# A change to a kernel

A Trainium2 kernel in raw Bass. Each change is traced through the code before it is run; then its result is given, and at the end why.

## The inputs

From the reference program:

~~~python
D_MODEL = 1024
BATCH = 1
SEQ = 1024
DEPTH = 1
DEC_BATCH = 1
DEC_SEQ = 32
PAST_LEN = 2048
CHUNK = 64
Q_BLOCK = 128
EPS = 1e-6
SB_HEADS = 8
SB_DIM = 64
SB_W = SB_HEADS * SB_DIM
MLA_HEADS = 8
MLA_NOPE = 64
MLA_ROPE = 32
MLA_V = 64
Q_RANK = 384
KV_RANK = 256
ROPE_THETA = 10000.0
MLA_W = MLA_HEADS * MLA_V
MIX_W = SB_W + MLA_W
SPLITS = (SB_W, 2 * SB_W, 3 * SB_W, 3 * SB_W + Q_RANK, 3 * SB_W + Q_RANK + KV_RANK)
IN_COLS = 3 * SB_W + Q_RANK + KV_RANK + MLA_ROPE
N_GROUPS = 4
EXP_PER_GROUP = 8
N_EXPERTS = N_GROUPS * EXP_PER_GROUP
TOP_K = 2
D_EXPERT = 256
kernel_name = 'streaming_hybrid_sb_mla_hmoe'
_drawn_inputs = setup_inputs
def setup_inputs(seed: int = 0) -> dict:
    key = jax.random.key(seed)
    ks = iter(jax.random.split(key, 48))
    f32 = jnp.float32
    def nrm(shape, scale=1.0):
        return jax.random.normal(next(ks), shape, f32) * scale
    def gain(n):
        return 1.0 + nrm((DEPTH, n), 0.05)
    D = D_MODEL
    return {
        'x_prompt': nrm((BATCH, SEQ, D)),
        'x_sample': nrm((DEC_BATCH, DEC_SEQ, D)),
        'cache_sb_k': nrm((DEPTH, DEC_BATCH, PAST_LEN, SB_HEADS, SB_DIM)),
        'cache_sb_v': nrm((DEPTH, DEC_BATCH, PAST_LEN, SB_HEADS, SB_DIM)),
        'cache_mla_ckv': nrm((DEPTH, DEC_BATCH, PAST_LEN, KV_RANK)),
        'cache_mla_kpe': nrm((DEPTH, DEC_BATCH, PAST_LEN, MLA_ROPE)),
        'c_prompt': nrm((BATCH, D)),
        'c_sample': nrm((DEC_BATCH, D)),
        'w_ada': nrm((DEPTH, D, 6 * D), 0.5 * D ** -0.5),
        'b_ada': nrm((DEPTH, 6 * D), 0.02),
        'g_mix': gain(D),
        'w_in': nrm((DEPTH, D, IN_COLS), D ** -0.5),
        'g_sb_q': gain(SB_DIM),
        'g_sb_k': gain(SB_DIM),
        'g_qa': gain(Q_RANK),
        'w_qb': nrm((DEPTH, Q_RANK, MLA_HEADS * (MLA_NOPE + MLA_ROPE)), Q_RANK ** -0.5),
        'g_kva': gain(KV_RANK),
        'w_kvb': nrm((DEPTH, KV_RANK, MLA_HEADS * (MLA_NOPE + MLA_V)), KV_RANK ** -0.5),
        'g_mq_nope': gain(MLA_NOPE),
        'g_mk_nope': gain(MLA_NOPE),
        'g_mq_pe': gain(MLA_ROPE),
        'g_mk_pe': gain(MLA_ROPE),
        'w_out': nrm((DEPTH, MIX_W, D), MIX_W ** -0.5),
        'g_ffn': gain(D),
        'w_rg': nrm((DEPTH, D, N_GROUPS), D ** -0.5),
        'b_rg': nrm((DEPTH, N_GROUPS), 0.01),
        'w_re': nrm((DEPTH, D, N_EXPERTS), D ** -0.5),
        'b_re': nrm((DEPTH, N_EXPERTS), 0.01),
        'w_gate': nrm((DEPTH, N_EXPERTS, D, D_EXPERT), D ** -0.5),
        'w_up': nrm((DEPTH, N_EXPERTS, D, D_EXPERT), D ** -0.5),
        'w_down': nrm((DEPTH, N_EXPERTS, D_EXPERT, D), D_EXPERT ** -0.5),
    }
def setup_inputs(seed=0):
    import zlib
    import numpy as np
    out = dict(_drawn_inputs(seed))
    spreads = {}
    factors = {'cache_sb_k': 5.928,
     'cache_mla_ckv': 5.691,
     'cache_mla_kpe': 8.0,
     'g_sb_q': 8.0,
     'g_qa': 8.0,
     'w_qb': 2.675,
     'g_mq_nope': 8.0,
     'g_mk_nope': 8.0,
     'g_mq_pe': 8.0,
     'g_ffn': 3.109,
     'b_rg': 8.0,
     'b_re': 8.0}
    for name, (base, spread) in spreads.items():
        noise = np.random.default_rng([zlib.crc32(name.encode()), seed]).standard_normal(out[name].shape)
        drawn = base * np.exp(spread * noise) if base else spread * noise
        out[name] = __import__('jax').numpy.asarray(drawn.astype(out[name].dtype))
    for name, factor in factors.items():
        out[name] = (out[name] * factor).astype(out[name].dtype)
    return out
~~~

## The kernel

This version passes the check below. Parts that the changes do not touch are left out, as marked.

~~~python
from contextlib import ExitStack
import numpy as np
import concourse.bass as bass
from concourse import mybir
F32 = mybir.dt.float32
BF16 = mybir.dt.bfloat16
U32 = mybir.dt.uint32
I32 = mybir.dt.int32
ALU = mybir.AluOpType
ACT = mybir.ActivationFunctionType
AX = mybir.AxisListType
P = 128
D = 1024
KD = D // P
SEQ, DEC, PAST = 1024, 32, 2048
PT = SEQ // P
NT = PT + 1
TOK = SEQ + DEC
# ... lines 19 to 26 left out
NG, EPG, NE, DE = 4, 8, 32, 256
SB_SCALE = SBD ** -0.5
MLA_SCALE = MK ** -0.5
PTILES = PAST // P
# ... lines 31 to 36 stand in the diff
               ("g_mk_pe", ROPE), ("g_kva", KR), ("g_qa", QR), ("b_rg", NG), ("b_re", NE)):
    ROWS[_n] = (_at, _at + _w)
    _at += _w
ROWW = _at
W_IN_PARTS = ((3 * SBW, INC), (0, SBW), (SBW, 2 * SBW), (2 * SBW, 3 * SBW))
VEC = {"b_ada": (0, 48), "g_mix": (48, 56), "g_ffn": (56, 64), "c_prompt": (64, 72), "c_sample": (72, 80)}
class Steps:
    def __init__(self, engine, sem):
        self.engine, self.sem, self.base, self.n, self.total = engine, sem, 0, 0, 0
    def __call__(self, ins):
        ins.then_inc(self.sem, 1)
        self.n += 1
        self.engine.wait_ge(self.sem, self.base + self.n)
    def enter(self, turn, per):
        self.base, self.n, self.per = self.total + turn * per, 0, per
    def leave(self, turns):
        assert self.n == self.per, (self.n, self.per)
        self.total += turns * self.per
        self.base, self.n = self.total, 0
    def straight(self):
        self.total += self.n
        self.base, self.n = self.total, 0
class Memory:
    def __init__(self, nc, stack):
        self.nc, self.stack = nc, stack
    def sb(self, name, shape, dt=F32):
        t = self.stack.enter_context(self.nc.sbuf_tensor(name, shape, dt))
        return t
    def ps(self, name, shape, dt=F32):
        return self.stack.enter_context(self.nc.psum_tensor(name, shape, dt))
    def sems(self, names):
        made = [self.nc.alloc_semaphore(n) for n in names.split()]
        USED.extend(made)
        return made
# ... lines 71 to 75 left out
def phase_a(nc, io, g):
    with ExitStack() as stack:
# ... lines 78 to 83 left out
        sig = m.sb("sig", [P, 16])
# ... lines 85 to 102 left out
        def _(sp):
# ... lines 104 to 118 left out
        def _(pool):
            step = Steps(pool, pool_step)
            step(nc.gpsimd.memset(g.ident[:], 0.0))
            step(nc.gpsimd.affine_select(out=g.ident[:], in_=g.ident[:], compare_op=ALU.not_equal, fill=1.0,
                                         base=0, pattern=[[-1, P]], channel_multiplier=1))
# ... lines 124 to 212 left out
def phase_b(nc, io, g):
    with ExitStack() as stack:
        m = Memory(nc, stack)
        x, x_in = g.x, g.x_in
        hT = m.sb("b_hT", [P, KD, P])
# ... lines 218 to 235 left out
        TA, TB, X = (m.ps(n, [P, 512]) for n in ("b_TA", "b_TB", "b_X"))
# ... lines 237 to 245 left out
        row = {n: g.rows[:, a:b] for n, (a, b) in ROWS.items()}
# ... lines 247 to 250 left out
        def tiles(engine, body, steps=None):
# ... lines 252 to 279 left out
            def body(i):
                T = width(i)
                if not last(i):
                    sp.wait_ge(ht_mm, i + 1)
                    if last(i + 1):
                        sp.dma_start(x[0:DEC, :], io["x_sample"]).then_inc(x_in, 16)
                    else:
                        sp.dma_start(x[:], io["x_prompt"][bass.ds((i + 1) * P, P), :]).then_inc(x_in, 16)
                sp.wait_ge(kpe_done, i + 1)
                sp.dma_start(out("o_ckv", i), ckv[0:T, :]).then_inc(st_ckv, 16)
                sp.dma_start(out("o_kpe", i), kpe[0:T, ROPE:2 * ROPE]).then_inc(st_kpe, 16)
                if not (isinstance(i, int) and i == 0):
                    queries_out(i - 1)
                sp.wait_ge(qk_norm, i + 1)
                sp.dma_start(out("o_k", i), qk[0:T, SBH:, :].rearrange("p h d -> p (h d)")).then_inc(st_k, 16)
                sp.wait_ge(v_evac, i + 1)
                sp.dma_start(out("o_v", i), g.v_sb[0:T, i, :]).then_inc(st_v, 16)
# ... lines 297 to 303 left out
            def transposes(dst, src, w, n, T, sem, wait):
                for s, v in wait:
                    pe.wait_ge(s, v)
                for j in range(n):
                    end = nc.tensor.transpose(dst[0:w, j * P:j * P + T], src(j), g.ident[0:T, 0:T])
                end.then_inc(sem, 1)
# ... lines 310 to 648 left out
        S, M = (m.ps(n, [P, 512]) for n in ("c_S", "c_M"))
# ... lines 650 to 662 left out
        def tiles(engine, parts, steps=None, per=0):
            def step(j, b):
                for lag, part in parts:
                    if not isinstance(j, int) or 0 <= 2 * j + b - lag < PTILES:
                        part(j * 2 + (b - lag), (b - lag) % 2, j + (b - lag) // 2)
# ... lines 668 to 680 left out
        def later(t, than=0):
            return not isinstance(t, int) or t > than
# ... lines 683 to 700 left out
            def body(t, b, n):
                rows = bass.ds(t * P, P)
                if later(t, 1):
                    sp.wait_ge(t1b, t - 1)
                sp.dma_start(cc[:, b], io["cache_mla_ckv"][rows, :]).then_inc(cc_in[b], 16)
                if later(t, 1):
                    sp.wait_ge(kn_done, t - 1)
                sp.dma_start(pc[:, b], io["cache_mla_kpe"][rows, :]).then_inc(pc_in[b], 16)
                sp.dma_start(v_s[:, bass.ds(t, 1), :], io["cache_sb_v"][rows, :].unsqueeze(1)).then_inc(v_in, 16)
                if later(t, 1):
                    sp.wait_ge(sum_mm, t - 1)
                sp.dma_start(wa[:, b], w_ada[:, :, bass.ds(8 * ACOLS + t * ACOLS, ACOLS)]).then_inc(wa_in[b], 16)
                if later(t, 1):
                    sp.wait_ge(t1a, t - 1)
                sp.dma_start(kc[:, b], io["cache_sb_k"][rows, :]).then_inc(kc_in[b], 16)
# ... lines 716 to 985 left out
            def shares(a):
                nc.vector.tensor_tensor(z[:, a, :], stick[:, a, 1:], stick[:, a, 0:SKEYS], ALU.subtract
                                        ).then_inc(prob, 1)
# ... lines 989 to 1037 left out
def phase_e(nc, io, g):
    with ExitStack() as stack:
# ... lines 1040 to 1092 left out
        def _(pool):
# ... lines 1094 to 1105 left out
            def scale(n):
                t, p = UNITS[n]
                W = (t + 1) * P
# ... lines 1109 to 1189 left out
            def products(n):
                t, p = UNITS[n]
                pe.wait_ge(ts_out, before(n + 1))
                pe.wait_ge(dv_done, t + 1)
                if n:
                    pe.wait_ge(os_out, n)
                product(n, OS, uT, g.v_sb).then_inc(pvs_mm, 1)
                pe.wait_ge(tm_out, before(n + 1))
                if n:
                    pe.wait_ge(om_out, n)
                product(n, OM, wT, g.v_m).then_inc(pvm_mm, 1)
# ... lines 1201 to 1263 left out
        def _(dve):
# ... lines 1265 to 1283 left out
            def shares(n):
                dve.wait_ge(exp_done, 2 * n + 2)
                if n >= 2:
                    dve.wait_ge(scaled, 2 * n - 2)
                nc.vector.reciprocal(sm[:, n % 2, 4:6], sm[:, n % 2, 2:4]).then_inc(rec_done, 1)
# ... lines 1289 to 1302 left out
def phase_fr(nc, io, g):
    with ExitStack() as stack:
# ... lines 1305 to 1308 left out
        rows = m.sb("f_rows", [P, 3, 2, D])
# ... lines 1310 to 1323 left out
        idx = m.sb("f_idx", [P, NE])
        rev = m.sb("f_rev", [P, NE])
        first_row = m.sb("f_first_row", [P, NE])
        lg = m.sb("f_lg", [P, NG + NE])
        top = m.sb("f_top", [P, 2, 6])
        eq = m.sb("f_eq", [P, NE])
        og = m.sb("f_og", [P, NG])
        ex = m.sb("f_ex", [P, 2, NG])
        masked = m.sb("f_masked", [P, NE])
        pick = m.sb("f_pick", [P, 2, 2, NE])
        both = m.sb("f_both", [P, 2, NE])
        cum = m.sb("f_cum", [P, NT + 1, NE])
        at = m.sb("f_at", [P, 2])
        dest = m.sb("f_dest", [P, 2, 2], U32)
# ... lines 1338 to 1344 stand in the diff
        K = m.ps("f_K", [P, 512])
        w_in = m.sems("f_w_in0 f_w_in1")
        x_in = m.sems("f_x_in0 f_x_in1")
        st_x2 = m.sems("f_st_x0 f_st_x1")
# ... lines 1349 to 1358 stand in the diff
            i = ORDER[n]
            return i, DEC if i == PT else P, int(i == PT)
        SPREADS = [(rows[:, 0, 0, :], g.modT[:, 16:24, 0]), (rows[:, 1, 0, :], g.scale_m[:, :, 0]),
                   (rows[:, 2, 0, :], g.modT[:, 24:32, 0]), (rows[:, 0, 1, :], g.modT[:, 16:24, 1]),
                   (rows[:, 1, 1, :], g.scale_m[:, :, 1]), (rows[:, 2, 1, :], g.modT[:, 24:32, 1]),
                   (g.gate_m[:, 0, :], g.modT[:, 40:48, 0]), (g.gate_m[:, 1, :], g.modT[:, 40:48, 1])]
        BANKS = [C[0], C[1], B]
        @block.sync
        def _(sp):
            w_out = io["w_out"].rearrange("(k p) n -> p k n", p=P)
            def rows_in(n):
                i, T, side = tile(n)
                if n >= 2:
                    sp.wait_ge(x2_done, n - 1)
                src = io["x_sample"] if side else io["x_prompt"][i * P:(i + 1) * P, :]
                sp.dma_start(xr[0:T, n % 2], src).then_inc(x_in[n % 2], 16)
            sp.dma_start(o[:], g.o_dram[SEQ:TOK, :]).then_inc(o_in, 16)
# ... lines 1376 to 1381 left out
            sp.wait_ge(pad_done, 1)
            sp.dma_start(g.list_dram.rearrange("(p n) o -> p n o", p=P), pad[:]).then_inc(z_out, 16)
            sp.wait_ge(z0, 1)
            sp.dma_start(io["y"][TOK:TOK + 112, :], zero[0:112]).then_inc(zero_in, 16)
            sp.dma_start(io["y"][TOK + 112:TOK + P, :], zero[112:P]).then_inc(zero_in, 16)
            for n in range(NT):
                i, T, side = tile(n)
# ... lines 1389 to 1401 left out
        def _(pool):
# ... lines 1403 to 1409 left out
            for n in range(NT):
                i, T, side = tile(n)
                pool.wait_ge(dest_done, n + 1)
                for k in range(2):
                    nc.gpsimd.indirect_dma_start(
                        out=g.list_dram[:, :],
                        out_offset=bass.IndirectOffsetOnAxis(ap=dest[0:T, n % 2, k:k + 1], axis=0),
# ... lines 1417 to 1420 left out
        def _(pe):
            def spread(s):
                _, col = SPREADS[s]
# ... lines 1424 to 1435 left out
            def project(n, c, ks):
                i, T, side = tile(n)
# ... lines 1438 to 1441 left out
            def sample_projected(n):
                pe.wait_ge(oT_done, 1)
                for k in range(KD):
                    for j in range(4):
                        r = j * DEC
                        end = nc.tensor.matmul(C[n % 2][r:r + DEC, 0:256], lhsT=oT[:, k, :],
                                               rhs=wo[:, k, j * 256:(j + 1) * 256], start=k == 0, stop=k == KD - 1,
                                               tile_position=(0, r))
                return end
            def turned(n):
                i, T, side = tile(n)
# ... lines 1453 to 1461 left out
            def routed(n):
                i, T, side = tile(n)
# ... lines 1464 to 1472 left out
            def ranked(n):
                i, T, side = tile(n)
                pe.wait_ge(both_done, n + 1)
                if n:
                    pe.wait_ge(dest_done, n)
# ... lines 1478 to 1480 left out
                nc.tensor.matmul(K[0:T, 0:NE], lhsT=g.ones[:, 0:T], rhs=cum[:, n, :], start=False, stop=True
                                 ).then_inc(rank_mm, 1)
# ... lines 1483 to 1487 left out
            for n in range(NT + 2):
                if n < NT:
                    i, T, side = tile(n)
# ... lines 1491 to 1506 left out
                if 1 <= n <= NT:
                    turned(n - 1)
                if n < NT and not side:
                    project(n, 1, range(4, KD)).then_inc(pr_mm, 1)
                if 1 <= n <= NT:
# ... lines 1512 to 1519 stand in the diff
                act.wait_ge(row_mm, s + 1)
                nc.scalar.activation(SPREADS[s][0], BANKS[s % 3][:], ACT.Copy).then_inc(row_act, 1)
            def sample_out():
                act.wait_ge(oT_mm, 1)
                nc.scalar.activation(oT[:], K[:, 0:KD * DEC].rearrange("p (k t) -> p k t", t=DEC), ACT.Copy
                                     ).then_inc(oT_done, 1)
            def h2_out(n):
                i, T, side = tile(n)
# ... lines 1528 to 1530 left out
                else:
                    act.wait_ge(zero_in, 32)
                nc.scalar.activation(h2T[:, :, 0:T], B[:].rearrange("p (k t) -> p k t", t=P)[:, :, 0:T], ACT.Copy
                                     ).then_inc(h2T_done, 1)
            def norm(n):
                i, T, side = tile(n)
# ... lines 1537 to 1544 left out
            def exponents(n):
                i, T, side = tile(n)
# ... lines 1547 to 1566 left out
        def _(dve):
# ... lines 1568 to 1572 left out
            def constants():
                dve.wait_ge(pool_step, 1)
                step(V.tensor_scalar(rown[:], rown[:], P - 1, None, ALU.bitwise_and))
                step(V.tensor_scalar(rowf[:], rown[:], float(PAD), None, ALU.add))
                step(V.memset(pad[:].bitcast(F32), 0.0))
                V.tensor_copy(pad[:, :, 0], rowf[:]).then_inc(pad_done, 1)
                dve.wait_ge(pool_step, 4)
                step(V.tensor_copy(idx[:], i32[:]))
                step(V.tensor_scalar(rev[:], idx[:], -1.0, float(NE), ALU.mult, ALU.add))
# ... lines 1582 to 1587 stand in the diff
                dve.wait_ge(pr_mm, n + 1)
                if n >= 2:
                    dve.wait_ge(st_x2[b], 16 * (n // 2))
                if side:
# ... lines 1592 to 1598 left out
                V.tensor_tensor(x2[0:T, b], x2[0:T, b], xr[0:T, b], ALU.add).then_inc(x2_done, 1)
            def normed(n):
                i, T, side = tile(n)
# ... lines 1602 to 1609 left out
                V.tensor_tensor(h2[0:T], h2[0:T], rows[0:T, 2, side, :], ALU.add).then_inc(h2_done, 1)
# ... lines 1611 to 1615 left out
            def picked(n):
                i, T, side = tile(n)
# ... lines 1618 to 1621 left out
                V.tensor_tensor(lg[0:T], R[0:T, 0:NG + NE], bias[0:T], ALU.add).then_inc(lg_done, 1)
# ... lines 1623 to 1635 left out
                V.tensor_reduce(top[0:T, b, 4:5], masked[0:T], AX.X, ALU.max).then_inc(diff, 1)
# ... lines 1637 to 1641 left out
                V.tensor_tensor(cum[0:T, n + 1, :], cum[0:T, n, :], both[0:T, b], ALU.add).then_inc(both_done, 1)
            def placed(n):
                i, T, side = tile(n)
# ... lines 1645 to 1651 left out
                dve.wait_ge(rank_mm, n + 1)
# ... lines 1653 to 1657 left out
                V.tensor_copy(dest[0:T, b, :], at[0:T]).then_inc(dest_done, 1)
# ... lines 1659 to 1663 left out
            for n in range(NT + 2):
# ... lines 1665 to 1668 left out
                    normed(n)
                if 1 <= n <= NT:
                    picked(n - 1)
# ... lines 1672 to 1792 stand in the diff
                sp.wait_ge(l_free, n + 1)
                load_gate_up(nc, io, g, sp, e, 0, l_w)
# ... lines 1795 to 1912 stand in the diff
                dve.wait_ge(l_sig, n + 1)
# ... lines 1914 to 1926 stand in the diff
INPUTS = ("x_prompt", "x_sample", "cache_sb_k", "cache_sb_v", "cache_mla_ckv", "cache_mla_kpe", "c_prompt",
          "c_sample", "w_ada", "b_ada", "g_mix", "w_in", "g_sb_q", "g_sb_k", "g_qa", "w_qb", "g_kva", "w_kvb",
          "g_mq_nope", "g_mk_nope", "g_mq_pe", "g_mk_pe", "w_out", "g_ffn", "w_rg", "b_rg", "w_re", "b_re",
          "w_gate", "w_up", "w_down")
def program(nc, io):
    USED.clear()
    g = Shared()
    with ExitStack() as stack:
# ... lines 1935 to 1939 left out
        g.list_dram = nc.dram_tensor("list_dram", [NE * REGION, 2], U32, kind="Internal").ap()
        g.qm_dram = nc.dram_tensor("qm_dram", [MH, MK, TOK], F32, kind="Internal").ap()
        g.ident = m.sb("ident", [P, P])
# ... lines 1943 to 1946 left out
        g.ones = m.sb("ones", [P, P])
        g.eps = m.sb("eps", [P, 1])
        g.rows = m.sb("rows", [P, ROWW])
# ... lines 1950 to 1956 left out
        g.w_in_loaded = m.sems("w_lat_loaded w_q_loaded w_k_loaded w_v_loaded")
        g.w_qb_loaded, g.w_kvb_loaded, g.rope_loaded = m.sems("w_qb_loaded w_kvb_loaded rope_loaded")
        with ExitStack() as keys:
# ... lines 1960 to 1965 left out
            with ExitStack() as weights:
# ... lines 1967 to 1971 left out
                g.x_in, = m.sems("x_in")
# ... lines 1973 to 1975 left out
            mixed = ExitStack()
            g.oT = mixed.enter_context(nc.sbuf_tensor("oT", [P, KD, SEQ], F32, side="right"))
            phase_e(nc, io, g)
# ... lines 1979 to 1999 stand in the diff
    pos = np.zeros(NT * P, np.float32)
    pos[:SEQ] = np.arange(SEQ)
    pos[SEQ:TOK] = PAST + np.arange(DEC)
# ... lines 2003 to 2014 left out
    arrays, io = {}, {}
# ... lines 2016 to 2019 left out
        io[name] = nc.dram_tensor(name, a.shape, mybir.dt.from_np(a.dtype), kind="ExternalInput").ap()
# ... lines 2021 to 2026 left out
    for name, shape, _ in outs:
        io[name] = nc.dram_tensor(name, shape, F32, kind="ExternalOutput").ap()
# ... lines 2029 to 2033 left out
        np.asarray(r.results[0][name]).reshape(shape) for name, _, shape in outs)
~~~

## The check

Each version is built for the chip and then run in the instruction-level simulator with its race detector on. The run must end, and the outputs must be finite and agree with the reference within bounds. A version can fail by a data race, a semaphore race, a deadlock, NaN or inf, wrong values, a read of memory that it has not written, or a refusal by the build. The simulator fills memory that was never written with NaN and refuses most reads of bytes that still belong to an earlier tile.

## Change 1, to the kernel above

~~~diff
--- before.py
+++ after.py
@@ -31,6 +31,7 @@
 SKEYS = PAST + DEC
 REGION = 9 * P
 PAD = TOK
+FIXED, SINGLE = 2, 20
 ROWS = {}
 _at = 0
 for _n, _w in (("g_sb_q", SBD), ("g_sb_k", SBD), ("g_mq_nope", NOPE), ("g_mk_nope", NOPE), ("g_mq_pe", ROPE),
@@ -1338,7 +1339,16 @@
         soft = m.sb("f_soft", [P, 2, 3])
         pair = m.sb("f_pair", [P, NT, 2, 2], U32)
         count = m.sb("f_count", [P, NE])
-        cmax = m.sb("f_cmax", [P, 1])
+        cmax = m.sb("f_cmax", [1, 1])
+        key = m.sb("f_key", [P, NE])
+        own = m.sb("f_own", [NE, 1])
+        rank = m.sb("f_rank", [NE, 1])
+        free = m.sb("f_free", [NE, 1])
+        base = m.sb("f_base", [NE, 1])
+        spot = m.sb("f_spot", [NE, NE])
+        keyi = m.sb("f_keyi", [1, NE], I32)
+        orderf = m.sb("f_orderf", [1, NE])
+        taken = m.sb("f_taken", [1, NE])
         C = [m.ps(f"f_C{b}", [P, D]) for b in range(2)]
         B = m.ps("f_B", [P, D])
         R = m.ps("f_R", [P, 512])
@@ -1349,10 +1359,10 @@
         listed = m.sems("f_listed0 f_listed1")
         (r_in, o_in, z0, z_out, row_mm, row_act, row_dve, oT_mm, oT_done, pr_mm, x2_done, ssq, rms, h2_done,
          h2T_mm, h2T_done, rt_mm, lg_done, diff, soft_done, both_done, rank_mm, dest_done, st_h2, dve_step,
-         pool_step, pad_done, zero_in) = m.sems(
+         pool_step, pad_done, zero_in, sorted_done) = m.sems(
             "f_r_in f_o_in f_z0 f_z_out f_row_mm f_row_act f_row_dve f_oT_mm f_oT_done f_pr_mm f_x2_done f_ssq "
             "f_rms f_h2_done f_h2T_mm f_h2T_done f_rt_mm f_lg_done f_diff f_soft_done f_both_done f_rank_mm "
-            "f_dest_done f_st_h2 f_dve_step f_pool_step f_pad_done f_zero_in")
+            "f_dest_done f_st_h2 f_dve_step f_pool_step f_pad_done f_zero_in f_sorted_done")
         block = stack.enter_context(nc.Block())
         bias = g.rows[:, ROWS["b_rg"][0]:ROWS["b_re"][1]]
         def tile(n):
@@ -1512,8 +1522,10 @@
                     routed(n - 1)
                 if n >= 2:
                     ranked(n - 2)
-            pe.wait_ge(dest_done, NT)
-            nc.tensor.matmul(K[:, 0:NE], lhsT=g.ones[:], rhs=cum[:, NT, :], start=True, stop=True).then_inc(rank_mm, 1)
+            nc.tensor.matmul(R[:, 2 * NE:3 * NE], lhsT=g.ones[:], rhs=cum[:, NT, :], start=True, stop=True
+                             ).then_inc(rank_mm, 1)
+            pe.wait_ge(sorted_done, 1)
+            nc.tensor.matmul(R[0:1, 3 * NE:4 * NE], lhsT=own[:], rhs=spot[:], start=True, stop=True).then_inc(rank_mm, 1)
         @block.scalar
         def _(act):
             def spread_out(s):
@@ -1582,6 +1594,10 @@
                 step(V.tensor_scalar(first_row[:], idx[:], float(REGION), None, ALU.mult))
                 step(V.memset(cum[:, 0, :], 0.0))
                 step(V.tensor_copy(cum[0:1, 0, :], first_row[0:1, :]))
+                step(V.tensor_scalar(free[:], pair[0:NE, 0, 0, 0:1], float(FIXED), None, ALU.is_ge))
+                step(V.tensor_scalar(base[:], pair[0:NE, 0, 0, 0:1], float(FIXED), None, ALU.min))
+                step(V.memset(taken[:, 0:SINGLE], float(P)))
+                step(V.memset(taken[:, SINGLE:], float(P // 2)))
             def residual(n):
                 i, T, side = tile(n)
                 b = n % 2
@@ -1672,121 +1688,161 @@
                 if n >= NT:
                     placed(n - 2)
             dve.wait_ge(rank_mm, NT + 1)
-            step(V.tensor_tensor(count[:], K[:, 0:NE], first_row[:], ALU.subtract))
-            step(V.tensor_copy(g.count[:], count[:]))
-            step(V.tensor_reduce(cmax[:], count[:], AX.X, ALU.max))
-            step(V.tensor_copy(g.longest[:], cmax[:]))
+            step(V.tensor_tensor(count[:], R[:, 2 * NE:3 * NE], first_row[:], ALU.subtract))
+            step(V.scalar_tensor_tensor(key[:], count[:], float(NE), idx[:], ALU.mult, ALU.add))
+            step(V.tensor_tensor(eq[0:NE], key[0:NE], g.ident[0:NE, 0:NE], ALU.mult))
+            step(V.tensor_reduce(own[:], eq[0:NE], AX.X, ALU.add))
+            step(V.tensor_scalar(eq[0:NE, FIXED:], key[0:NE, FIXED:], own[:], None, ALU.is_gt))
+            step(V.tensor_reduce(rank[:], eq[0:NE, FIXED:], AX.X, ALU.add))
+            step(V.tensor_scalar(rank[:], rank[:], free[:], base[:], ALU.mult, ALU.add))
+            V.tensor_scalar(spot[:], idx[0:NE], rank[:], None, ALU.is_equal).then_inc(sorted_done, 1)
+            dve.wait_ge(rank_mm, NT + 2)
+            step(V.tensor_copy(keyi[:], R[0:1, 3 * NE:4 * NE]))
+            step(V.tensor_scalar(g.order[:], keyi[:], NE - 1, None, ALU.bitwise_and))
+            step(V.tensor_copy(orderf[:], g.order[:]))
+            step(V.tensor_tensor(orderf[:], R[0:1, 3 * NE:4 * NE], orderf[:], ALU.subtract))
+            step(V.tensor_scalar(g.count[:], orderf[:], 1.0 / NE, None, ALU.mult))
+            step(V.scalar_tensor_tensor(orderf[:], orderf[:], 1.0 / NE, taken[:], ALU.mult, ALU.subtract))
+            step(V.tensor_reduce(cmax[:], orderf[:], AX.X, ALU.max))
+            step(V.tensor_scalar(g.longest[:], cmax[:], 0.0, None, ALU.max))
 def load_gate_up(nc, io, g, engine, e, b, sem):
-    engine.dma_start(g.w_gate[b][:], io["w_gate"][e].rearrange("(p k) n -> p k n", p=P)).then_inc(sem, 16)
-    engine.dma_start(g.w_up[b][:], io["w_up"][e].rearrange("(p k) n -> p k n", p=P)).then_inc(sem, 16)
+    engine.dma_start(g.w_gu[b][:, 0], io["w_gate"][e].rearrange("(p k) n -> p k n", p=P)).then_inc(sem, 16)
+    engine.dma_start(g.w_gu[b][:, 1], io["w_up"][e].rearrange("(p k) n -> p k n", p=P)).then_inc(sem, 16)
 def load_down(nc, io, g, engine, e, b, sem):
     engine.dma_start(g.w_down[b][:], io["w_down"][e].rearrange("(p k) n -> p k n", p=P)).then_inc(sem, 16)
+def expert_blocks():
+    blocks = [(r,) for r in range(FIXED)]
+    single, paired = list(range(FIXED, SINGLE)), list(range(SINGLE, NE))
+    n = len(paired) // 2
+    for i in range(n):
+        blocks += [(r,) for r in single[i * len(single) // n:(i + 1) * len(single) // n]]
+        blocks.insert(len(blocks) - 1, tuple(paired[2 * i:2 * i + 2]))
+    return blocks
 def phase_g(nc, io, g):
     with ExitStack() as stack:
         m = Memory(nc, stack)
         FT = DE // P
-        TURN = 4
-        wg, wu, wd = g.w_gate, g.w_up, g.w_down
-        ix = [m.sb(f"g_ix{r}", [P, 2], U32) for r in range(TURN)]
-        sl = [m.sb(f"g_sl{b}", [P, 2], U32) for b in range(2)]
-        xg = m.sb("g_xg", [P, TURN, D])
+        HALF = P // 2
+        ROWSETS = 4
+        blocks = expert_blocks()
+        NB = len(blocks)
+        order = [(b, h) for b in range(NB) for h in range(len(blocks[b]))]
+        place = {bh: q for q, bh in enumerate(order)}
+        scatters_ahead = [sum(len(x) for x in blocks[:b]) for b in range(NB + 1)]
+        wgu, wd = g.w_gu, g.w_down
+        SLOTS = len(wgu)
+        li = [m.sb(f"g_li{b}", [P, 2], U32) for b in range(NB)]
+        second = {b: m.sb(f"g_li{b}_second", [HALF, 2], U32) for b in range(NB) if len(blocks[b]) > 1}
+        l_li = m.sb("g_l_li", [P, 2], U32)
+        xg = m.sb("g_xg", [P, ROWSETS, D])
         xT = m.sb("g_xT", [P, KD, P])
-        sig = m.sb("g_sig", [P, FT, P])
-        side = m.sb("g_side", [P, 2, 2])
+        sig = m.sb("g_sig", [P, DE])
+        side = m.sb("g_side", [P, 2])
         share = m.sb("g_share", [P, D])
-        hid = m.sb("g_hid", [P, 2, FT, P])
+        hid = m.sb("g_hid", [P, DE])
+        hT = m.sb("g_hT", [P, 2, FT, P])
         y = m.sb("g_y", [P, 2, D])
         X = m.ps("g_X", [P, D])
-        GU = [m.ps(f"g_GU{b}", [P, 2 * FT, P]) for b in range(2)]
+        GU = m.ps("g_GU", [P, 2 * DE])
+        H = m.ps("g_H", [P, 512])
         Y = [m.ps(f"g_Y{b}", [P, D]) for b in range(2)]
-        xT_mm, xT_done, gu_mm, sig_done, hid_done, dn_mm, y_done, st_y, dve_step, started, cleared, l_side = m.sems(
-            "g_xT_mm g_xT_done g_gu_mm g_sig_done g_hid_done g_dn_mm g_y_done g_st_y g_dve_step g_started g_cleared l_side")
-        sl_in = m.sems("g_sl0 g_sl1")
+        xT_mm, xT_done, gu_mm, sig_done, hid_done, hT_mm, hT_done, dn_mm, y_done, st_y, dve_step, cleared, started, l_side = m.sems(
+            "g_xT_mm g_xT_done g_gu_mm g_sig_done g_hid_done g_hT_mm g_hT_done g_dn_mm g_y_done g_st_y g_dve_step "
+            "g_cleared g_started l_side")
         wgu_in, wd_in = g.wgu_in, g.wd_in
-        ix_in = m.sems("g_ix_in0 g_ix_in1 g_ix_in2 g_ix_in3")
-        xg_in = m.sems("g_xg_in0 g_xg_in1 g_xg_in2 g_xg_in3")
-        (l_free, l_w, l_ix, l_xg, l_xT_mm, l_xT, l_gu, l_sig, l_hid, l_dn, l_y, l_st, l_step) = m.sems(
-            "l_free l_w l_ix l_xg l_xT_mm l_xT l_gu l_sig l_hid l_dn l_y l_st l_step")
+        li_in = [m.sems(f"g_li_in{b}")[0] for b in range(NB)]
+        xg_in = m.sems(" ".join(f"g_xg_in{r}" for r in range(ROWSETS)))
+        (l_free, l_w, l_ix, l_xg, l_xT_mm, l_xT, l_gu, l_sig, l_hid, l_hT_mm, l_hT, l_dn, l_y, l_st, l_step) = m.sems(
+            "l_free l_w l_ix l_xg l_xT_mm l_xT l_gu l_sig l_hid l_hT_mm l_hT l_dn l_y l_st l_step")
         block = stack.enter_context(nc.Block())
-        def experts(engine, parts, steps=None, per=0):
-            def step(j, r):
-                for lag, part in parts:
-                    if r >= lag:
-                        part(j * TURN + (r - lag), j, r - lag)
-                    elif not (isinstance(j, int) and j == 0):
-                        part(j * TURN + (r - lag), j - 1, r - lag + TURN)
-            for r in range(TURN):
-                step(0, r)
-            if steps:
-                steps.straight()
-            with engine.Fori(1, NE // TURN) as j:
-                if steps:
-                    steps.enter(j - 1, per)
-                for r in range(TURN):
-                    step(j, r)
-            if steps:
-                steps.leave(NE // TURN - 1)
-            for e in range(NE, NE + max(lag for lag, _ in parts)):
-                for lag, part in parts:
-                    if e - lag < NE:
-                        part(e - lag, (e - lag) // TURN, (e - lag) % TURN)
-        def later(e, than=0):
-            return not isinstance(e, int) or e > than
-        def use(j, r):
-            return j * (TURN // 2) + r // 2
-        def long_lists(engine, body):
+        def long_lists(engine, body, with_expert=False):
             longest = engine.value_load(g.longest[0:1, 0:1], min_val=0, max_val=TOK)
             done = engine.alloc_register("done")
             engine.reg_mov(done, 0)
-            with engine.If(longest > P):
-                with engine.Fori(0, NE) as e:
-                    count = engine.value_load(g.count[0:1, bass.ds(e, 1)], min_val=0, max_val=TOK)
-                    with engine.Fori(1, REGION // P) as r:
-                        with engine.If(count > r * P):
-                            body(e, r * P, engine.snap(done))
-                            engine.reg_add(done, done, 1)
-        def scatter(pool, b, sem):
-            nc.gpsimd.indirect_dma_start(out=io["y"][:, :], in_=y[:, b, :], in_offset=None,
-                                         out_offset=bass.IndirectOffsetOnAxis(ap=sl[b][:, 0:1], axis=0),
+            with engine.If(longest > 0):
+                for first, end, taken in ((0, SINGLE, P), (SINGLE, NE, HALF)):
+                    with engine.Fori(first, end) as r:
+                        count = engine.value_load(g.count[0:1, bass.ds(r, 1)], min_val=0, max_val=TOK)
+                        e = None
+                        if with_expert:
+                            e = engine.value_load(g.order[0:1, bass.ds(r, 1)], min_val=0, max_val=NE - 1)
+                        with engine.Fori(0, (TOK - taken + P - 1) // P) as n:
+                            with engine.If(count > n * P + taken):
+                                body(e, n * P + taken, engine.snap(done))
+                                engine.reg_add(done, done, 1)
+        def scatter(rows, li, sem):
+            nc.gpsimd.indirect_dma_start(out=io["y"][:, :], in_=rows, in_offset=None,
+                                         out_offset=bass.IndirectOffsetOnAxis(ap=li[:, 0:1], axis=0),
                                          compute_op=ALU.add).then_inc(sem, 16)
-        def gather(pool, r, sem):
+        def gather(r, li, sem):
             nc.gpsimd.indirect_dma_start(out=xg[:, r, :], out_offset=None, in_=g.h2_dram[:, :],
-                                         in_offset=bass.IndirectOffsetOnAxis(ap=ix[r][:, 0:1], axis=0),
+                                         in_offset=bass.IndirectOffsetOnAxis(ap=li[:, 0:1], axis=0),
                                          bounds_check=TOK - 1, oob_is_err=False).then_inc(sem, 16)
         def transposes(r):
             rows = xg[:, r, :].rearrange("p (c k) -> p k c", k=KD)
             for k in range(KD):
                 end = nc.tensor.transpose(X[:, k * P:(k + 1) * P], rows[:, k, :], g.ident[:])
             return end
-        def gate_up(b, r):
-            for f in range(2 * FT):
-                w = (wg, wu)[f // FT]
-                for k in range(KD):
-                    end = nc.tensor.matmul(GU[b][:, f, :], lhsT=w[r][:, k, :].rearrange("p (c h) -> p h c", h=FT)[:, f % FT, :],
-                                           rhs=xT[:, k, :], start=k == 0, stop=k == KD - 1)
+        def gate_up(slots):
+            n = P // len(slots)
+            for k in range(KD):
+                for h, s in enumerate(slots):
+                    end = nc.tensor.matmul(GU[h * n:h * n + n, :], lhsT=xT[:, k, h * n:h * n + n], rhs=wgu[s][:, :, k, :],
+                                           start=k == 0, stop=k == KD - 1, tile_position=(0, h * n))
             return end
-        def down(b, r):
+        def hid_transposes():
+            cols = hid[:].rearrange("p (c k) -> p k c", k=FT)
+            for k in range(FT):
+                end = nc.tensor.transpose(H[:, k * P:(k + 1) * P], cols[:, k, :], g.ident[:])
+            return end
+        def down(b, slots):
+            n = P // len(slots)
             for c in range(2):
                 for k in range(FT):
-                    end = nc.tensor.matmul(Y[b][:, c * 512:(c + 1) * 512], lhsT=hid[:, b, k, :],
-                                           rhs=wd[r][:, k, c * 512:(c + 1) * 512], start=k == 0, stop=k == FT - 1)
+                    for h, s in enumerate(slots):
+                        end = nc.tensor.matmul(Y[b][h * n:h * n + n, c * 512:(c + 1) * 512], lhsT=hT[:, b, k, h * n:h * n + n],
+                                               rhs=wd[s][:, k, c * 512:(c + 1) * 512], start=k == 0, stop=k == FT - 1,
+                                               tile_position=(0, h * n))
             return end
+        def lists(b):
+            return 16 if b not in second else 48
+        def slots_of(b):
+            return [place[b, h] % SLOTS for h in range(len(blocks[b]))]
         @block.sync
         def _(sp):
-            def list_in(e, j, r):
-                if later(e, TURN - 1):
-                    sp.wait_ge(xg_in[r], j * 16)
-                sp.dma_start(ix[r][:], g.list_dram[bass.ds(e * REGION, P), :]).then_inc(ix_in[r], 16)
-            def weights(e, j, r):
-                if not later(e, 1):
-                    return
-                if later(e, TURN - 1):
-                    sp.wait_ge(gu_mm, e - (TURN - 1))
-                load_gate_up(nc, io, g, sp, e, r, wgu_in[r])
-                if later(e, TURN - 1):
-                    sp.wait_ge(dn_mm, e - (TURN - 1))
-                load_down(nc, io, g, sp, e, r, wd_in[r])
-            experts(sp, ((0, list_in), (0, weights)))
+            experts = {r: r for r in range(FIXED)}
+            def expert(r):
+                if r not in experts:
+                    experts[r] = sp.value_load(g.order[0:1, r:r + 1], min_val=0, max_val=NE - 1)
+                return experts[r]
+            def list_in(b):
+                n = P // len(blocks[b])
+                for h, r in enumerate(blocks[b]):
+                    sp.dma_start(li[b][h * n:h * n + n, :], g.list_dram[bass.ds(expert(r) * REGION, n), :]
+                                 ).then_inc(li_in[b], 16)
+                    if h:
+                        sp.dma_start(second[b][:], g.list_dram[bass.ds(expert(r) * REGION, n), :]).then_inc(li_in[b], 16)
+            def weights(q):
+                b, h = order[q]
+                s = q % SLOTS
+                if q >= SLOTS:
+                    sp.wait_ge(gu_mm, order[q - SLOTS][0] + 1)
+                load_gate_up(nc, io, g, sp, expert(blocks[b][h]), s, wgu_in[s])
+                if q >= SLOTS:
+                    sp.wait_ge(dn_mm, order[q - SLOTS][0] + 1)
+                load_down(nc, io, g, sp, expert(blocks[b][h]), s, wd_in[s])
+            for b in range(FIXED):
+                list_in(b)
+            for q in range(FIXED, SLOTS):
+                b, h = order[q]
+                if h == 0:
+                    list_in(b)
+                weights(q)
+            for q in range(SLOTS, NE):
+                b, h = order[q]
+                if h == 0:
+                    list_in(b)
+                weights(q)
             sp.wait_ge(st_y, 16 * NE)
             sp.sem_inc(l_free, 1)
             def long_body(e, row, n):
@@ -1795,118 +1851,154 @@
                 load_down(nc, io, g, sp, e, 0, l_w)
                 sp.wait_ge(l_st, n * 16 + 16)
                 sp.sem_inc(l_free, 1)
-            long_lists(sp, long_body)
+            long_lists(sp, long_body, True)
         @block.gpsimd
         def _(pool):
-            def rows_in(e, j, r):
-                pool.wait_ge(ix_in[r], j * 16 + 16)
-                if later(e, TURN - 1):
-                    pool.wait_ge(xT_mm, e - (TURN - 1))
+            def rows_in(b):
+                pool.wait_ge(li_in[b], lists(b))
+                if b >= ROWSETS:
+                    pool.wait_ge(xT_mm, b - ROWSETS + 1)
                 else:
-                    pool.wait_ge(cleared, r + 1)
-                pool.sem_inc(started, 1)
-                gather(pool, r, xg_in[r])
-            def results_out(e, j, r):
-                pool.wait_ge(y_done, e + 1)
-                if later(e):
-                    pool.wait_ge(st_y, e * 16)
-                pool.sem_inc(started, 1)
-                scatter(pool, r % 2, st_y)
-            for r in range(TURN):
+                    pool.wait_ge(cleared, b + 1)
+                gather(b % ROWSETS, li[b], xg_in[b % ROWSETS])
+            def results_out(b):
+                pool.wait_ge(y_done, b + 1)
+                if b:
+                    pool.wait_ge(st_y, 16 * scatters_ahead[b])
+                if b not in second:
+                    scatter(y[:, b % 2, :], li[b], st_y)
+                    return
+                scatter(y[0:HALF, b % 2, :], li[b][0:HALF], st_y)
+                pool.wait_ge(st_y, 16 * scatters_ahead[b] + 16)
+                scatter(y[HALF:, b % 2, :], second[b], st_y)
+            for r in range(ROWSETS):
                 nc.gpsimd.memset(xg[:, r, :], 0.0).then_inc(cleared, 1)
-            experts(pool, ((0, rows_in), (3, results_out)))
+            for s in range(NB + ROWSETS):
+                if s < NB:
+                    rows_in(s)
+                if s >= ROWSETS:
+                    results_out(s - ROWSETS)
             def long_body(e, row, n):
                 pool.wait_ge(l_free, n + 1)
                 pool.sem_inc(started, 1)
-                nc.gpsimd.dma_start(ix[0][:], g.list_dram[bass.ds(e * REGION + row, P), :]).then_inc(l_ix, 16)
-                nc.gpsimd.dma_start(sl[0][:], g.list_dram[bass.ds(e * REGION + row, P), :]).then_inc(l_ix, 16)
-                pool.wait_ge(l_ix, n * 32 + 32)
+                nc.gpsimd.dma_start(l_li[:], g.list_dram[bass.ds(e * REGION + row, P), :]).then_inc(l_ix, 16)
+                pool.wait_ge(l_ix, n * 16 + 16)
                 pool.sem_inc(started, 1)
-                gather(pool, 0, l_xg)
+                gather(0, l_li, l_xg)
                 pool.wait_ge(l_y, n + 1)
                 pool.sem_inc(started, 1)
-                scatter(pool, 0, l_st)
-            long_lists(pool, long_body)
+                scatter(y[:, 0, :], l_li, l_st)
+            long_lists(pool, long_body, True)
         @block.tensor
         def _(pe):
-            def rows_turned(e, j, r):
-                pe.wait_ge(xg_in[r], j * 16 + 16)
-                if later(e):
-                    pe.wait_ge(xT_done, e)
-                transposes(r).then_inc(xT_mm, 1)
-            def first_products(e, j, r):
-                pe.wait_ge(wgu_in[r], j * 32 + 32)
-                pe.wait_ge(xT_done, e + 1)
-                if later(e, 1):
-                    pe.wait_ge(hid_done, e - 1)
-                gate_up(r % 2, r).then_inc(gu_mm, 1)
-            def second_products(e, j, r):
-                pe.wait_ge(wd_in[r], j * 16 + 16)
-                pe.wait_ge(hid_done, e + 1)
-                if later(e, 1):
-                    pe.wait_ge(y_done, e - 1)
-                down(r % 2, r).then_inc(dn_mm, 1)
-            experts(pe, ((1, first_products), (0, rows_turned), (2, second_products)))
+            def first_products(b):
+                for h in range(len(blocks[b])):
+                    q = place[b, h]
+                    pe.wait_ge(wgu_in[q % SLOTS], 32 * (q // SLOTS) + 32)
+                pe.wait_ge(xT_done, b + 1)
+                if b:
+                    pe.wait_ge(hid_done, b)
+                gate_up(slots_of(b)).then_inc(gu_mm, 1)
+            def rows_turned(b):
+                pe.wait_ge(xg_in[b % ROWSETS], 16 * (b // ROWSETS) + 16)
+                if b:
+                    pe.wait_ge(xT_done, b)
+                transposes(b % ROWSETS).then_inc(xT_mm, 1)
+            def second_products(b):
+                for h in range(len(blocks[b])):
+                    q = place[b, h]
+                    pe.wait_ge(wd_in[q % SLOTS], 16 * (q // SLOTS) + 16)
+                pe.wait_ge(hT_done, b + 1)
+                if b >= 2:
+                    pe.wait_ge(y_done, b - 1)
+                down(b % 2, slots_of(b)).then_inc(dn_mm, 1)
+            def hidden_turned(b):
+                pe.wait_ge(hid_done, b + 1)
+                if b:
+                    pe.wait_ge(hT_done, b)
+                hid_transposes().then_inc(hT_mm, 1)
+            for s in range(NB + 2):
+                if 1 <= s <= NB:
+                    first_products(s - 1)
+                if s < NB:
+                    rows_turned(s)
+                if s >= 2:
+                    second_products(s - 2)
+                if 1 <= s <= NB:
+                    hidden_turned(s - 1)
             def long_body(e, row, n):
                 pe.wait_ge(l_xg, n * 16 + 16)
                 transposes(0).then_inc(l_xT_mm, 1)
                 pe.wait_ge(l_xT, n + 1)
                 pe.wait_ge(l_w, n * 48 + 48)
-                gate_up(0, 0).then_inc(l_gu, 1)
+                gate_up([0]).then_inc(l_gu, 1)
                 pe.wait_ge(l_hid, n + 1)
-                down(0, 0).then_inc(l_dn, 1)
+                hid_transposes().then_inc(l_hT_mm, 1)
+                pe.wait_ge(l_hT, n + 1)
+                down(0, [0]).then_inc(l_dn, 1)
             long_lists(pe, long_body)
         @block.scalar
         def _(act):
-            def squash(b):
-                return nc.scalar.activation(sig[:], GU[b][:, 0:FT, :], ACT.Sigmoid)
-            def sigmoids(e, j, r):
-                act.wait_ge(gu_mm, e + 1)
-                if later(e):
-                    act.wait_ge(hid_done, e)
-                squash(r % 2).then_inc(sig_done, 1)
-            def places(e, j, r):
-                if later(e, 1):
-                    act.wait_ge(st_y, (e - 1) * 16)
-                act.dma_start(sl[r % 2][:], g.list_dram[bass.ds(e * REGION, P), :]).then_inc(sl_in[r % 2], 16)
-            experts(act, ((0, sigmoids), (1, places)))
+            def squash():
+                return nc.scalar.activation(sig[:], GU[:, 0:DE], ACT.Sigmoid)
+            def hidden_out(b):
+                return nc.scalar.activation(hT[:, b], H[:, 0:FT * P].rearrange("p (k t) -> p k t", t=P), ACT.Copy)
+            for b in range(NB):
+                act.wait_ge(gu_mm, b + 1)
+                if b:
+                    act.wait_ge(hid_done, b)
+                squash().then_inc(sig_done, 1)
+                act.wait_ge(hT_mm, b + 1)
+                if b >= 2:
+                    act.wait_ge(dn_mm, b - 1)
+                hidden_out(b % 2).then_inc(hT_done, 1)
             def long_body(e, row, n):
                 act.wait_ge(l_gu, n + 1)
-                squash(0).then_inc(l_sig, 1)
+                squash().then_inc(l_sig, 1)
+                act.wait_ge(l_hT_mm, n + 1)
+                hidden_out(0).then_inc(l_hT, 1)
             long_lists(act, long_body)
         @block.vector
         def _(dve):
             step = Steps(dve, dve_step)
             def rows_out():
                 return nc.vector.tensor_copy(xT[:], X[:].rearrange("p (k t) -> p k t", t=P))
-            def gated(b, mark):
-                mark(nc.vector.tensor_tensor(sig[:], GU[b][:, 0:FT, :], sig[:], ALU.mult))
-                return nc.vector.tensor_tensor(hid[:, b], GU[b][:, FT:, :], sig[:], ALU.mult)
-            def rows_turned(e, j, r):
-                dve.wait_ge(xT_mm, e + 1)
-                if later(e):
-                    dve.wait_ge(gu_mm, e)
+            def gated(mark):
+                mark(nc.vector.tensor_tensor(sig[:], GU[:, 0:DE], sig[:], ALU.mult))
+                return nc.vector.tensor_tensor(hid[:], GU[:, DE:], sig[:], ALU.mult)
+            def rows_turned(b):
+                dve.wait_ge(xT_mm, b + 1)
+                if b:
+                    dve.wait_ge(gu_mm, b)
                 rows_out().then_inc(xT_done, 1)
-            def shares(b, mark):
-                mark(nc.vector.tensor_scalar(side[:, b, 0:1], sl[b][:, 0:1], float(SEQ), None, ALU.is_lt))
-                mark(nc.vector.tensor_scalar(side[:, b, 1:2], sl[b][:, 0:1], float(SEQ), None, ALU.is_ge))
-                mark(nc.vector.tensor_scalar(share[:], g.gate_m[:, 0, :], side[:, b, 0:1], None, ALU.mult))
-                mark(nc.vector.scalar_tensor_tensor(share[:], g.gate_m[:, 1, :], side[:, b, 1:2], share[:],
+            def shares(li, mark):
+                mark(nc.vector.tensor_scalar(side[:, 0:1], li[:, 0:1], float(SEQ), None, ALU.is_lt))
+                mark(nc.vector.tensor_scalar(side[:, 1:2], li[:, 0:1], float(SEQ), None, ALU.is_ge))
+                mark(nc.vector.tensor_scalar(share[:], g.gate_m[:, 0, :], side[:, 0:1], None, ALU.mult))
+                mark(nc.vector.scalar_tensor_tensor(share[:], g.gate_m[:, 1, :], side[:, 1:2], share[:],
                                                     ALU.mult, ALU.add))
-            def weighted(b):
-                return nc.vector.scalar_tensor_tensor(y[:, b, :], Y[b][:], sl[b][:, 1:2].bitcast(F32), share[:],
+            def weighted(b, li):
+                return nc.vector.scalar_tensor_tensor(y[:, b, :], Y[b][:], li[:, 1:2].bitcast(F32), share[:],
                                                       ALU.mult, ALU.mult)
-            def results(e, j, r):
-                dve.wait_ge(sl_in[r % 2], use(j, r) * 16 + 16)
-                shares(r % 2, step)
-                dve.wait_ge(dn_mm, e + 1)
-                weighted(r % 2).then_inc(y_done, 1)
-            def products(e, j, r):
-                dve.wait_ge(sig_done, e + 1)
-                if later(e, 1):
-                    dve.wait_ge(dn_mm, e - 1)
-                gated(r % 2, step).then_inc(hid_done, 1)
-            experts(dve, ((0, rows_turned), (1, products), (2, results)), step, 5 * TURN)
+            def results(b):
+                dve.wait_ge(li_in[b], lists(b))
+                shares(li[b], step)
+                dve.wait_ge(dn_mm, b + 1)
+                if b >= 2:
+                    dve.wait_ge(st_y, 16 * scatters_ahead[b - 1])
+                weighted(b % 2, li[b]).then_inc(y_done, 1)
+            def products(b):
+                dve.wait_ge(sig_done, b + 1)
+                if b:
+                    dve.wait_ge(hT_mm, b)
+                gated(step).then_inc(hid_done, 1)
+            for s in range(NB + 2):
+                if 1 <= s <= NB:
+                    products(s - 1)
+                if s < NB:
+                    rows_turned(s)
+                if s >= 2:
+                    results(s - 2)
             def long_body(e, row, n):
                 dve.wait_ge(l_xT_mm, n + 1)
                 rows_out().then_inc(l_xT, 1)
@@ -1914,13 +2006,13 @@
                 def mark(ins):
                     ins.then_inc(l_step, 1)
                     dve.wait_ge(l_step, n + 1)
-                gated(0, mark).then_inc(l_hid, 1)
-                dve.wait_ge(l_ix, n * 32 + 32)
+                gated(mark).then_inc(l_hid, 1)
+                dve.wait_ge(l_ix, n * 16 + 16)
                 sides = Steps(dve, l_side)
                 sides.enter(n, 4)
-                shares(0, sides)
+                shares(l_li, sides)
                 dve.wait_ge(l_dn, n + 1)
-                weighted(0).then_inc(l_y, 1)
+                weighted(0, l_li).then_inc(l_y, 1)
             long_lists(dve, long_body)
 class Shared:
     pass
@@ -1979,21 +2071,21 @@
         retire_semaphores(nc)
         m = Memory(nc, stack)
         g.gate_m = m.sb("gate_m", [P, 2, D])
-        g.count = m.sb("count", [P, NE], I32)
-        g.longest = m.sb("longest", [P, 1], I32)
-        g.wgu_in = m.sems("wgu_in0 wgu_in1 wgu_in2 wgu_in3")
-        g.wd_in = m.sems("wd_in0 wd_in1 wd_in2 wd_in3")
-        g.w_gate, g.w_up, g.w_down = [], [], []
+        g.count = m.sb("count", [1, NE], I32)
+        g.order = m.sb("order", [1, NE], I32)
+        g.longest = m.sb("longest", [1, 1], I32)
+        g.wgu_in = m.sems("wgu_in0 wgu_in1 wgu_in2 wgu_in3 wgu_in4 wgu_in5")
+        g.wd_in = m.sems("wd_in0 wd_in1 wd_in2 wd_in3 wd_in4 wd_in5")
+        g.w_gu, g.w_down = [], []
         def weight_slot(b):
-            g.w_gate.append(m.sb(f"w_gate{b}", [P, KD, DE]))
-            g.w_up.append(m.sb(f"w_up{b}", [P, KD, DE]))
+            g.w_gu.append(m.sb(f"w_gu{b}", [P, 2, KD, DE]))
             g.w_down.append(m.sb(f"w_down{b}", [P, DE // P, D]))
-        weight_slot(0)
-        weight_slot(1)
+        for b in range(FIXED):
+            weight_slot(b)
         phase_fr(nc, io, g)
         mixed.close()
-        weight_slot(2)
-        weight_slot(3)
+        for b in range(FIXED, 6):
+            weight_slot(b)
         phase_g(nc, io, g)
 def rope_table():
     inv = np.float32(10000.0) ** (-np.arange(0, ROPE, 2, dtype=np.float32) / np.float32(ROPE))
~~~

### Trace

1. Hunks in order.
 - Constants `FIXED, SINGLE = 2, 20`.
 - phase_fr tiles: `cmax` shrinks; `key`, `own`, `rank`, `free`, `base`, `spot`, `keyi`, `orderf`, `taken` are new. New semaphore `sorted_done`.
 - PE tail: the count product moves from K to R columns 64:96 and loses `pe.wait_ge(dest_done, NT)`; a second product goes to R[0:1, 96:128].
 - DVE constants: four new steps. DVE tail: sort by count into `g.order`, `g.count`, `g.longest`.
 - Weights: `w_gu` [P,2,KD,DE], six slots.
 - phase_g: unrolled 26 blocks, paired experts in 64-row halves, token-major hidden with a transpose through H, `li[b]` lists, new `long_lists`.

2. Blocks by hand. `single` is 2..19, `paired` 20..31, n=6. Each i adds three singles and inserts the pair before the last one: (2),(3),(20,21),(4), and so on. NB = 2+24 = 26; `order` has 2+18+12 = 32 entries = NE. q4,q5 are block 4; q6 is block 5. `scatters_ahead[26]` = 32, matching `sp.wait_ge(st_y, 16 * NE)`.

3. Does the lost `dest_done` wait expose anything? The product reads `cum[:, NT]`, last written with `both_done`; `ranked(NT-1)` on PE already did `pe.wait_ge(both_done, n + 1)` = NT. K is no longer the target. R was last read by `V.tensor_tensor(lg..., R...)`, earlier in `picked` than the `both_done` instruction; VectorE is in order, and the later ops follow from lg. How `cum` gets rows beyond 32 for the sample tile lies in lines left out and is not altered. `rank_mm` may now reach NT+1 before `placed` waits for NT; all its increments come from PE in program order, so the threshold is still met by the right product.

4. Second product: `own` is complete by its step, `spot` by `sorted_done`. DVE's read of R[:, 64:96] is stepped before `sorted_done`, so no bank collision. `start=True` clears bits, not data, as the Trainium skill's PSUM page has it, and nothing accumulates there afterwards.

5. Sort arithmetic. key = 32·count + idx, unique, at most 32·1056+31 = 33823, exact in fp32. rank[p] counts columns 2..31 above it, 0..29 for p≥2; times `free` plus `base` gives p for p<2 and 2..31 otherwise. This needs pair[p,0,0,0] = p; its writer is in left-out lines, and the new reads sit after the existing `dve.wait_ge(pool_step, 4)`. `spot` is a permutation, so R[0,96+j] is one key. keyi & 31 gives the expert; (key − expert)/32 is the count exactly. `taken` is 128 for 0:20 and 64 from 20. `longest` = max(0, excess). Each op but the one that writes `spot`, which increments `sorted_done`, is stepped, and each tile is filled before it is read. PSUM operands: one per instruction.

6. Space in phase g. Slots 6·24 KiB = 144; gate_m 8; xg 16; xT 4; share 4; y 8; hT 2; sig and hid 1 each: 188 KiB, plus about 1 KiB of ident/ones and 4 KiB of rows, near 193 against about 208. The remaining globals are partly unseen but look small (modT, scale_m). oT is released by `mixed.close()` before slots 2 to 5. PSUM: X 2, GU 1, H 1, Y 4 = 8 banks, exact. Semaphores: roughly 71 for phase g beside phase_fr's 37, which are not retired, against the 256 on the core, of which some are reserved.

7. Products. w_gate rows are p·8+k, xT comes from columns c·8+k: they match. hid columns c·2+k match w_down rows p·2+k. `gate_up` writes [n,512], one bank. For pairs the output starts at partition 0 or 64 with tile_position (0,0) or (0,64), K=128. Do the two `start=True` groups in one bank clear each other? The Trainium skill's PSUM page bounds a zero region by written quadrants: halves 0-63 and 64-127 are separate, and distinct column tiles may use one bank together. Closed.

8. Handshakes, block b. GU: PE waits `hid_done` b, which follows both sigmoid and multiply. sig: ACT waits `hid_done` b. hid: DVE waits `hT_mm` b. H: PE waits `hT_done` b. hT[b%2]: ACT waits `dn_mm` b-1, so block b-2 is consumed. Y[b%2]: `y_done` b-1. xT: `gu_mm` b. y[b%2]: `st_y` 16·scatters_ahead[b-1], all scatters through b-2, both halves of a pair included. xg: `xT_mm` b-3 for slot b%4. For b=6 in slot 2: gather waits xT_mm 3, block 2 turned; PE waits xg_in[2] 32.

9. Weights and lists. q=6, slot 0: waits gu_mm order[0]+1 = 1, PE needs 32·1+32 = 64. Slots 0 and 1 first come from phase_fr as before, for experts 0 and 1, which the sort pins at ranks 0 and 1. q=10 waits order[4] = block 4, a pair whose q4 and q5 are already issued. q=31, slot 1, waits order[25]'s block, last use 32·5+32 = 192. li_in reaches 16 or 48, every reader waits for the full total, and `li[b]` is never rewritten.

10. Can the in-order queues lock? SP's list for the block of q comes after weights(q-1), which needs dn_mm for block(q-7). That needs PE step block(q-7)+2, hence lists through block(q-7)+2. Seven entries hold at most two pairs, so q's block is at least 5 later: those lists are out already. Pool gathers b+4 before scattering b; DVE results(b) waits only for scatters through b-2, at Pool step b+2, whose gather waits xT_mm b-1. On ACT, hT_mm b+1 needs products(b), which needs sig_done just given. At s=26 and 27 the tails run first_products(25), second_products(24), hidden_turned(25), then second_products(25). No cycle.

11. Removed `started` increments before the main gathers and scatters: is the wait still effective? phase_fr's `pool.wait_ge(dest_done, n + 1)` stands directly before an indirect DMA in the same form. The removed ACT list loads take `sl_in` with them; DVE and scatters now wait on `li_in` instead, the scatter through y_done.

12. Long lists. taken=128: rows 128..1024, the end at 1152 = REGION. taken=64: rows 64..960, the end at 1088. Pool and SP read `g.order` for the expert. `l_ix` is 16 per turn on both waiters. `l_free` follows all 32 scatters, so xg[0], y[0], slot 0, H and hT[0] are idle. Pad rows carry weight 0 and rows TOK+j, distinct within one scatter.

13. Remaining doubt: SP holds 30 loaded expert values, and `rhs=wgu[s][:, :, k, :]` is a two-level free pattern of 512. The Trainium skill does not give a register limit; the lines show no refusal. The riskiest new access is the reuse of `y[b % 2]` and paired scatters, closed by `dve.wait_ge(st_y, 16 * scatters_ahead[b - 1])`. The forecast is that the version runs through and matches.

Verdict before the run: it passes the check (chance of passing: 77 in 100).

### Result

The version passed the check.

## Why change 1 passed

A near version failed with a data race:

~~~text
PsumBankConflict: PSUM bank conflict (core 0): DVE READ(f_K) and the earlier PE WRITE(f_K) both use PSUM bank 7, partitions 0-31, and nothing orders them: the earlier instruction is PE instruction #3579 and engine DVE is only synchronized with PE instructions through #3578.
Prior Instruction I-6758 :  PE Matmult out=[dt.float32@f_K_set+64:[[512, 128], [1, 32]]] in=[dt.float32@f_cum_set+288:[[320, 128], [1, 32]], dt.float32@ones_set:[[128, 128], [1, 128]]] start_tensor_calc=True stop_tensor_calc=True tile_size=(128, 128) tile_position=(0, 0)  update:S[f_rank_mm]++1
[cut]
~~~

From that version to this one (the hunks that bear on the fault; 2 others are left out):

~~~diff
--- before.py
+++ after.py
@@ -1523,8 +1523,8 @@
                 if n >= 2:
                     ranked(n - 2)
-            nc.tensor.matmul(K[:, 2 * NE:3 * NE], lhsT=g.ones[:], rhs=cum[:, NT, :], start=True, stop=True
+            nc.tensor.matmul(R[:, 2 * NE:3 * NE], lhsT=g.ones[:], rhs=cum[:, NT, :], start=True, stop=True
                              ).then_inc(rank_mm, 1)
             pe.wait_ge(sorted_done, 1)
-            nc.tensor.matmul(K[0:1, 3 * NE:4 * NE], lhsT=own[:], rhs=spot[:], start=True, stop=True).then_inc(rank_mm, 1)
+            nc.tensor.matmul(R[0:1, 3 * NE:4 * NE], lhsT=own[:], rhs=spot[:], start=True, stop=True).then_inc(rank_mm, 1)
         @block.scalar
         def _(act):
@@ -1689,5 +1689,5 @@
                     placed(n - 2)
             dve.wait_ge(rank_mm, NT + 1)
-            step(V.tensor_tensor(count[:], K[:, 2 * NE:3 * NE], first_row[:], ALU.subtract))
+            step(V.tensor_tensor(count[:], R[:, 2 * NE:3 * NE], first_row[:], ALU.subtract))
             step(V.scalar_tensor_tensor(key[:], count[:], float(NE), idx[:], ALU.mult, ALU.add))
             step(V.tensor_tensor(eq[0:NE], key[0:NE], g.ident[0:NE, 0:NE], ALU.mult))
@@ -1698,8 +1698,8 @@
             V.tensor_scalar(spot[:], idx[0:NE], rank[:], None, ALU.is_equal).then_inc(sorted_done, 1)
             dve.wait_ge(rank_mm, NT + 2)
-            step(V.tensor_copy(keyi[:], K[0:1, 3 * NE:4 * NE]))
+            step(V.tensor_copy(keyi[:], R[0:1, 3 * NE:4 * NE]))
             step(V.tensor_scalar(g.order[:], keyi[:], NE - 1, None, ALU.bitwise_and))
             step(V.tensor_copy(orderf[:], g.order[:]))
-            step(V.tensor_tensor(orderf[:], K[0:1, 3 * NE:4 * NE], orderf[:], ALU.subtract))
+            step(V.tensor_tensor(orderf[:], R[0:1, 3 * NE:4 * NE], orderf[:], ALU.subtract))
             step(V.tensor_scalar(g.count[:], orderf[:], 1.0 / NE, None, ALU.mult))
             step(V.scalar_tensor_tensor(orderf[:], orderf[:], 1.0 / NE, taken[:], ALU.mult, ALU.subtract))
~~~

The likeliest break is the count product after the PE loop, which lost `pe.wait_ge(dest_done, NT)`. In the kernel before the change that wait kept it behind `placed`, the reader of K. Now only the target protects it: `R[:, 2 * NE:3 * NE]`.

The last printed VectorE read of R before the tail is `V.tensor_tensor(lg[0:T], R[0:T, 0:NG + NE], ...)`. It comes before the increment of `both_done`, and `ranked` on PE waits `pe.wait_ge(both_done, n + 1)`, so NT at the last trip, before this product.

The near version wrote `K[:, 2 * NE:3 * NE]`. Its message names that matmul: output at f_K_set+64, rhs at f_cum_set+288, which is NT · NE = 9 · 32. The VectorE read is likely in the last `placed`: `rank_mm` at NT orders it after PE instruction #3578, not #3579. Columns 64:96 differ from `K[0:T, 0:NE]`, yet bank 7 and partitions 0-31 are shared.

The rule is in the message and in the Trainium skill's PSUM page: engines are kept apart by bank and quadrant, not by address. The page gives PSUM_COLLISION for overlapping accesses on the chip; not run. The `started` increments are not tested by this message.

The trace in hindsight. The forecast was right. Step 3 decided it: it saw that K is no longer the target, that `rank_mm` may reach NT+1 before `placed` waits for NT, and that `both_done` covers R.

Step 13 ranks the reuse of `y[b % 2]` as riskiest; the near run points to the count product instead.

Steps 3, 5 and 9 leaned on left-out lines: the rows of `cum` for the short tile, the writer of `pair`, and the first loads of slots 0 and 1. Step 6 guessed the unseen globals, and step 11 leaned on likeness to another indirect DMA. The pass settles, for build and simulator, the space, the expert values held by SP and the `wgu[s][:, :, k, :]` operand.

To carry over. When a change drops a wait before a PSUM matmul, list the last accesses by other engines to the target's whole bank and quadrant, and find the semaphore that puts each before the matmul; disjoint columns do not help.
